# Two-layer recurrent, attention and mixture-of-experts forward pass over 256 tokens

A Trainium2 kernel in Tile, and a series of changes to it. Each change is traced through the code, then its result is given.

The kernel keeps 256 tokens of width 1024 in `xr` and adds four parts to it: a recurrent mixer, a dense feed-forward block, differential attention with a router, and eight experts of which each token uses two. In the mixer, generators such as `heads`, `chain` and `out_half` are advanced one `yield` at a time by the letters of `PLAN`, so independent work alternates on the engines. In the expert part, `onehot` and `gather` collect the tokens of an expert, `hidden` and `down` run its units, and `give_back` adds the weighted result into `xa`, which is stored to `out`. Expert weights come through a `Stream`, whose loads walk around the slots listed in `raws`. Tile orders each write and read of a tile, and a load into a used slot waits for the readers of the tile that it replaces.

## The inputs

The reference program's inputs, by name, type and shape:

~~~text
x: float32 [1, 256, 1024]
positions: int32 [1, 256]
e_ln_mix: float32 [1, 1024]
e_w_in: float32 [1, 1024, 2816]
e_conv_w: float32 [1, 4, 512]
e_conv_b: float32 [1, 512]
e_gate_a_w: float32 [1, 8, 64, 64]
e_gate_a_b: float32 [1, 512]
e_gate_x_w: float32 [1, 8, 64, 64]
e_gate_x_b: float32 [1, 512]
e_lru_lambda: float32 [1, 512]
e_shift_mu: float32 [1, 1792]
e_w0: float32 [1, 512]
e_w2: float32 [1, 64, 512]
e_a0: float32 [1, 512]
e_a2: float32 [1, 64, 512]
e_g2: float32 [1, 128, 512]
e_k_k: float32 [1, 512]
e_k_a: float32 [1, 512]
e_r_k: float32 [1, 8, 64]
e_gn_w: float32 [1, 512]
e_gn_b: float32 [1, 512]
e_w_out: float32 [1, 1024, 1024]
e_ln_ffn: float32 [1, 1024]
e_ffn_gate: float32 [1, 1024, 2816]
e_ffn_up: float32 [1, 1024, 2816]
e_ffn_down: float32 [1, 2816, 1024]
o_ln_mix: float32 [1, 1024]
o_w_qkv: float32 [1, 1024, 3072]
o_q_norm: float32 [1, 64]
o_k_norm: float32 [1, 64]
o_lambda_q1: float32 [1, 64]
o_lambda_k1: float32 [1, 64]
o_lambda_q2: float32 [1, 64]
o_lambda_k2: float32 [1, 64]
o_subln: float32 [1, 128]
o_w_o: float32 [1, 1024, 1024]
o_ln_ffn: float32 [1, 1024]
o_router: float32 [1, 1024, 8]
o_moe_gate: float32 [1, 8, 1024, 3584]
o_moe_up: float32 [1, 8, 1024, 3584]
o_moe_down: float32 [1, 8, 3584, 1024]
~~~

## The kernel

This version passes the check below. Parts that the changes do not touch are left out, as marked.

~~~python
import itertools
import math
from contextlib import ExitStack
import numpy as np
import concourse.bass as bass
import concourse.bacc as bacc
import concourse.tile as tile
from concourse import mybir
from concourse.bass_utils import run_bass_kernel_spmd
F32 = mybir.dt.float32
F32R = mybir.dt.float32r
I32 = mybir.dt.int32
U8 = mybir.dt.uint8
AF = mybir.ActivationFunctionType
ALU = mybir.AluOpType
AX = mybir.AxisListType
PSUM = bass.MemoryType.PSUM
D = 1024
T = 256
NE = 8
FFN = 2816
ED = 3584
LAMBDA_INIT = 0.8 - 0.6 * math.exp(-0.3)
RMS_EPS = 1e-6
GN_EPS = 64e-5
C_DECAY = math.exp(-0.5)
NEG = -1.0e30
CAP = 96
CAPS = (96, 96, 96, 96, 96, 64, 64, 64)
BATCHES = ((0,), (5, 1), (2, 6), (3, 4), (7,))
UNITS = (256, 256, 256, 128)
NR3 = 3
PC = {}
_n = 0
for _name, _w in (("ln0", 8), ("ln1", 8), ("ln2", 8), ("ln3", 8), ("mu", 14), ("w0", 4), ("a0", 4), ("k_k", 4),
                  ("k_a", 4), ("r_k", 4), ("gn_w", 4), ("gn_b", 4), ("cw", 16), ("cb", 4),
                  ("ba", 4), ("bx", 4), ("lam", 4), ("qg", 1), ("kg", 1), ("sub", 1)):
    PC[_name] = (_n, _w)
    _n += _w
NPC = _n
CF = {"ident": (0, 128), "blk2": (128, 2), "iota8": (130, 8), "freq": (138, 8), "su": (146, 128),
      "ones": (274, 128), "blk": (402, 128), "iota": (530, 128), "caus": (658, 256), "id32": (914, 32)}
NCF = 946
NCF0 = 146
LEVELS = (1, 2, 4, 8, 16)
NCI = 256 + 32 * len(LEVELS)
def _shape_constants():
    p = np.arange(128)[:, None]
    j = np.arange(128)[None, :]
    cf = np.zeros((128, NCF), np.float32)
    def put(name, v):
        a, w = CF[name]
        cf[:, a:a + w] = v
# ... lines 54 to 68 left out
    ci[:, 128:256] = p <= j
    r, j = p % 32, np.arange(32)[None, :]
    for n, b in enumerate(LEVELS):
        ci[:, 256 + 32 * n:288 + 32 * n] = (r // (2 * b) == j // (2 * b)) & (r % (2 * b) >= b) & (j % (2 * b) < b)
    return cf, ci
PLAN = "hhhhhhhhhhhhhhhhhhhhhhhhhaahhhhhhaahaahhaaahhhhhahhhbbbahhabhhhhhhbhaa0hb0h0hh0hhhhfbhcbbfhfbfb0fhfcfhfchhhhb0ffffhhchbcb1111hcfcc1fgchffhhfchf1hhccgcgg1hdgdf0ddddggfddgdfc2222gg2dd22ddd333ggff333f3ggggooooonoooN"
PLAN2 = "qqqqqqqqqQQQkkkQQqkqkqqQQ0QQQ0QQqQ1QQQQ1QK0v22QqqkKqqqqQk13KvKv2vvvVKK3vv4w45K3vV654VwyyxyozoV75V6vwVxV67VV7xVzozo"
K_ORDER = (0, 2, 1, 3, 4, 6, 5, 7)
NWARM = 8
def body(tc, I, out, stop=None):
    nc = tc.nc
    V, S, G, PE = nc.vector, nc.scalar, nc.gpsimd, nc.tensor
    with ExitStack() as ctx:
        def pool(st, name, bufs, **k):
            return st.enter_context(tc.tile_pool(name=name, bufs=bufs, reuse_waits="tile", **k))
# ... lines 84 to 87 left out
        xr = resid.tile([128, 2, D], F32, name="x")
        for t in range(2):
            nc.sync.dma_start(xr[:, t, :], I["x"][:, t, :])
        cf = consts.tile([128, NCF], F32, name="cf")
        pc = consts.tile([128, NPC], F32, name="pc")
        ci = consts.tile([128, NCI], U8, name="ci")
        nc.sync.dma_start(cf[:, :NCF0], I["cf"][:, :NCF0])
        def C(name):
            a, w = CF[name]
            return cf[:, a:a + w]
        def P(name, i=None):
            a, w = PC[name]
            return pc[:, a:a + w] if i is None else pc[:, a + i:a + i + 1]
        ident = C("ident")
        def split(hi, lo, src, E=V):
            S.activation(hi, src, AF.Copy)
            E.tensor_tensor(lo, src, hi.bitcast(F32), op=ALU.subtract)
        wps = [pool(ctx, "wp", 3)] * 3
        nw = [0]
        def load(src, n=2048):
            pl, tag = raws[nraw[0] % len(raws)]
            raw = pl.tile([128, 2048], F32, name="raw", tag=tag)
# ... lines 110 to 112 left out
        def hi_lo():
            pl = wps[nw[0] % len(wps)]
            nw[0] += 1
            w = pl.tile([128, 2, 1024], F32R, name="w")
            return w[:, 0], w[:, 1]
        def wsplit(raw, i):
            hi, lo = hi_lo()
            split(hi, lo, raw[:, i * 1024:(i + 1) * 1024])
            return hi, lo
        def wtile(src, parts, n=2048):
            raw = load(src, n)
            return [wsplit(raw, i) for i in range(parts)]
        class Stream:
            def __init__(self, srcs):
                self.srcs, self.raws, self.used = iter(srcs), [], 0
            def load_to(self, n):
                while len(self.raws) < n:
                    self.raws.append(load(next(self.srcs)))
            def next(self):
                self.used += 1
                self.load_to(self.used)
                return self.raws[self.used - 1]
        def mm(o, l, r, start=True, stop=True):
            PE.matmul(o, l, r, start=start, stop=stop, skip_group_check=True)
        def mm3(o, lh, rh, start, stop):
            mm(o, lh[0], rh[0], start, False)
            mm(o, lh[0], rh[1], False, False)
            mm(o, lh[1], rh[0], False, stop)
# ... lines 141 to 146 left out
        def rsqrt_steps(pl, x, n, name):
            y = pl.tile([128, n], I32, name=name + "y")
            t = pl.tile([128, n], F32, name=name + "t")
# ... lines 150 to 159 left out
        def result_of(g):
            while True:
                try:
                    next(g)
                except StopIteration as r:
                    return r.value
        def rsqrt(*a):
            return result_of(rsqrt_steps(*a))
        def x_part(hT, ps, tag, h, gain, ks=None):
            for k in (range(4 * h, 4 * h + 4, 2) if ks is None else ks):
                p = ps.tile([128, 2, T], F32, name=tag)
                for a in range(2):
                    for t in range(2):
                        PE.transpose(p[:, a, t * 128:(t + 1) * 128],
                                     xr[:, t, (k + a) * 128:(k + a + 1) * 128], ident)
                for a in range(2):
                    g = P(gain, k + a)
                    hi = hT[0][:, k + a, :]
                    if len(hT) == 1 and a == 1:
                        V.tensor_scalar(hi, p[:, a, :], g, None, op0=ALU.mult)
                        continue
                    S.activation(hi, p[:, a, :], AF.Copy, scale=g)
                    if len(hT) == 2:
                        V.scalar_tensor_tensor(hT[1][:, k + a, :], p[:, a, :], g, hi.bitcast(F32),
                                               op0=ALU.mult, op1=ALU.subtract)
        def sq_part(ss, h, junk):
            for t in range(2):
                S.activation(junk, xr[:, t, h * 512:(h + 1) * 512], AF.Square, accum_out=ss[:, h, t:t + 1])
        def rstd_steps(pl, ss, name):
            V.tensor_tensor(ss[:, 0, :], ss[:, 0, :], ss[:, 1, :], op=ALU.add)
            yield
            V.tensor_scalar(ss[:, 0, :], ss[:, 0, :], 1.0 / D, RMS_EPS, op0=ALU.mult, op1=ALU.add)
            yield
            return (yield from rsqrt_steps(pl, ss[:, 0, :], 2, name))
        def rstd(*a):
            return result_of(rstd_steps(*a))
        def add_half(acc, h):
            w = slice(h * 512, (h + 1) * 512)
            for t in range(2):
                V.tensor_tensor(xr[:, t, w], acc[t], xr[:, t, w], op=ALU.add)
        def tok_steps(acc, aT, ks, wt, start, stop):
            for n, k in enumerate(ks):
                hi, lo = wt[n // 2]
                w = slice((n % 2) * 512, (n % 2 + 1) * 512)
                for t in range(2):
                    tt = slice(t * 128, (t + 1) * 128)
                    mm3(acc[t], (aT[0][:, k, tt], aT[1][:, k, tt]), (hi[:, w], lo[:, w]),
                        start and n == 0, stop and n == len(ks) - 1)
                yield
        def tok_mm(*a):
            run(tok_steps(*a))
        def run(g):
            for _ in g:
                pass
        def seq(*gens):
            for g in gens:
                yield from g
# ... lines 217 to 220 left out
        def dump():
            nc.sync.dma_start(out.rearrange("(t p) d -> p t d", p=128), xr)
        hTp = pool(ctx, "hT", 1)
        def new_hT():
            return (hTp.tile([128, 8, T], F32R, name="hThi"), hTp.tile([128, 8, T], F32R, name="hTlo"))
        ssp = pool(ctx, "ssp", 2)
        with ExitStack() as st:
# ... lines 228 to 233 left out
            dp = one.tile([128, 72], F32, name="dp")
# ... lines 235 to 245 left out
            raw0 = raws[0][0].tile([128, 2048], F32, name="raw")
# ... lines 247 to 251 left out
            with tc.tile_pool(name="m_n", bufs=1) as tp:
                ss = ssp.tile([128, 2, 2], F32, name="ss")
                junk = tp.tile([128, 2, 512], F32, name="junk")
                xn = tp.tile([128, 2, D], F32, name="xn")
# ... lines 256 to 267 left out
                p = psw.tile([128, 128], F32, name="pw")
# ... lines 269 to 281 left out
                pk = [(psc if k % 2 else pse).tile([128, 2, T], F32, name="pc" if k % 2 else "pe") for k in range(4)]
# ... lines 283 to 304 left out
            def load_w(i):
                wq[i] = wtile(I["w_in"][i], 2)
            def proj(i):
# ... lines 308 to 310 left out
                p = psw.tile([128, T], F32, name="pw")
# ... lines 312 to 320 left out
            lora = one.tile([128, 3, 512], F32, name="lora")
            nc.sync.dma_start(lora, I["lora"])
            nc.sync.dma_start(cf[:, NCF0:], I["cf"][:, NCF0:])
            with tc.tile_pool(name="m_ci", bufs=1) as tp:
                ci32 = tp.tile([128, NCI], I32, name="ci32")
# ... lines 326 to 332 left out
            zero = one.tile([128, 128], F32, name="zero")
            V.memset(zero, 0.0)
            def shifted(dst, p, i):
                S.activation(dst, p, AF.Copy, scale=omu[:, i:i + 1])
                V.scalar_tensor_tensor(dst[:, 1:], p[:, :T - 1], P("mu", i), dst[:, 1:],
# ... lines 338 to 342 left out
            for i in range(4):
                t_ = ab.tile([128, 2, 2, 2, 2, 128], F32, name=f"AB{i}")
                G.memset(t_, 0.0)
                ABs.append(t_)
                t_ = ab.tile([128, 4, 128], F32, name=f"G{i}")
                G.memset(t_, 0.0)
                Gs.append(t_)
            for i in range(2):
                t_ = ab.tile([128, len(LEVELS), 4, 32], F32, name=f"X{i}")
# ... lines 352 to 354 left out
                t_ = ab.tile([64, 4, 64], F32, name=f"R64{i}")
# ... lines 356 to 371 left out
            wa = one.tile([128, T], F32, name="wa")
            xg = one.tile([128, T], F32, name="xg")
            def low_rank():
                p = [psw.tile([128, T], F32, name="pw") for _ in range(2)]
# ... lines 376 to 391 left out
            gw = one.tile([128, 2, 4, 128], F32, name="gw")
            yT = (one.tile([128, 8, T], F32R, name="yThi"), one.tile([128, 8, T], F32R, name="yTlo"))
            osb = one.tile([128, 2, 8, 64], F32, name="osb")
            mask = ci[:, 0:256][:, None, :].to_broadcast([128, 2, 256])
            st_ = [{} for _ in range(4)]
            def elem(hp):
                d = st_[hp]
                cs = slice(hp * 128, (hp + 1) * 128)
                k0 = wk.tile([128, T], F32, name="k0")
                shifted(k0, (yield from proj(2 + 3 * hp)), 6 + hp)
                r0 = wk.tile([128, T], F32, name="r0")
                shifted(r0, (yield from proj(3 + 3 * hp)), 2 + hp)
                v0 = wk.tile([128, T], F32, name="v0")
                shifted(v0, (yield from proj(4 + 3 * hp)), 10 + hp)
                pd = pse.tile([128, 2, T], F32, name="pe")
                mm(pd[:, 0, :], lora[:, 0, cs], wa)
                mm(pd[:, 1, :], lora[:, 1, cs], wa)
                ta = wk.tile([128, T], F32, name="ta", bufs=1)
                w = wk.tile([128, T], F32, name="tmp")
# ... lines 411 to 414 left out
                Wc = wk.tile([128, 2, 129], F32, name="Wc", bufs=1)
                Wi = wk.tile([128, 2, 128], F32, name="Wi", bufs=1)
                mid = wk.tile([128, 3], F32, name="mid", bufs=4)
# ... lines 418 to 426 left out
                sq = wk.tile([128, T], F32, name="tmp")
                S.activation(sq, k0, AF.Square, scale=P("k_k", hp))
                pn = pse.tile([128, 2, T], F32, name="pe")
# ... lines 430 to 432 left out
                kss = wk.tile([128, 4], F32, name="kss")
                V.tensor_scalar(kss, pn[:, 0, 0:4], 1e-24, None, op0=ALU.max)
                rn = rsqrt(wk, kss, 4, "kn")
                rnb = wk.tile([128, 4, 64], F32, name="rnb", bufs=1)
                S.activation(rnb, rn[:, :, None].to_broadcast([128, 4, 64]), AF.Copy)
                yield
                pn = pse.tile([128, 2, T], F32, name="pe")
# ... lines 440 to 442 left out
                kk = wk.tile([128, 2, 128], F32, name="kk", bufs=1)
# ... lines 444 to 446 left out
                ar = wk.tile([128, 2, 2, 128], F32, name="ar", bufs=4)
                V.scalar_tensor_tensor(ar[:, 0], kk, -1.0, Wc[:, :, 0:128], op0=ALU.mult, op1=ALU.mult)
                V.tensor_tensor(ar[:, 1], r0.rearrange("p (a b) -> p a b", a=2), Wc[:, :, 1:], op=ALU.mult)
                bw = wk.tile([128, 2, 128], F32, name="bw")
# ... lines 451 to 453 left out
                tk = wk.tile([128, T], F32, name="tmp")
                S.activation(tk, ta, AF.Identity, scale=kah[:, hp:hp + 1], bias=okah[:, hp:hp + 1])
                V.tensor_tensor(k0, k0, tk, op=ALU.mult)
                kw = wk.tile([128, 2, 128], F32, name="kw")
                V.tensor_tensor(kw, k0.rearrange("p (a b) -> p a b", a=2), Wi, op=ALU.mult)
                yield
                qb = wk.tile([128, T], F32, name="tmp")
                V.scalar_tensor_tensor(qb, r0, P("r_k", hp), k0, op0=ALU.mult, op1=ALU.mult)
                pb = pse.tile([128, 2, T], F32, name="pe")
                mm(pb[:, 0, :], C("blk"), qb)
                b_ = one.tile([128, T], F32, name=f"bon{hp}")
# ... lines 465 to 467 left out
            def ptile(hp):
                return psi[hp % 2].tile([128, 4, 128], F32, name="pi")
            def ctile():
                return psc.tile([128, 4, 128], F32, name="pc")
            def scores(hp):
                d = st_[hp]
                bw, kw, ar, v0 = d["bw"], d["kw"], d["ar"], d["v0"]
                AB = ABs[hp]
# ... lines 476 to 488 left out
                tok = ab.tile([128, 4, 128], F32, name="tok", bufs=4)
# ... lines 490 to 492 left out
            def inverse(hp):
# ... lines 494 to 496 left out
                def blk(i, n=32):
                    return slice(i * n, (i + 1) * n)
                def AT(c, rows, cols):
                    return ABs[hp][rows, 0, c // 2, c % 2, 0, cols]
# ... lines 501 to 506 left out
                R = None
                for n in range(nl):
                    Xp = blocks_mm(lambda c, b: AT(c, b, b), lambda c, b: id32[b] if n == 0 else R[b, c, :])
                    om = ci[:, 256 + 32 * n:288 + 32 * n][:, None, :].to_broadcast([128, 4, 32])
                    X = Xs[q][:, n]
# ... lines 512 to 515 left out
                    else:
                        Rp = blocks_mm(lambda c, b: Gm[b, c, :], lambda c, b: X[b, c, :])
                        R = wk.tile([128, 4, 32], F32, name=f"R{q}", bufs=1)
                        S.activation(R, Rp, AF.Copy)
                    Gm = wk.tile([128, 4, 32], F32, name=f"Gm{q}", bufs=1)
# ... lines 521 to 530 left out
                X = wk.tile([128, 4, 32], F32, name=f"R{q}", bufs=1)
# ... lines 532 to 547 left out
                X = wk.tile([128, 4, 64], F32, name=f"X64{q}", bufs=1)
# ... lines 549 to 555 left out
            def chain(hp):
                d = st_[hp]
                AB = ABs[hp]
                tok, ar, mid, Gf = d["tok"], d["ar"], d["mid"], Gs[hp]
                Sb = None
                for t in range(2):
# ... lines 562 to 568 left out
                    xs = wk.tile([128, 128], F32, name="xs", bufs=4)
# ... lines 570 to 575 left out
                    sa = wk.tile([128, 128], F32, name="sa", bufs=4)
# ... lines 577 to 579 left out
                    if t == 0:
                        mm(px[:, 2, :], tok[:, 3, :], vt, True, False)
                        mm(px[:, 2, :], tok[:, 2, :], sa, False, True)
                        Sb = wk.tile([128, 128], F32, name="Sb")
# ... lines 584 to 598 left out
            def gnorm(hp):
                o4 = osb[:, :, 2 * hp:2 * hp + 4, :]
                st8 = wk.tile([128, 2, 2, 4], F32, name="gst")
# ... lines 602 to 604 left out
                o2 = wk.tile([128, 2, 4, 64], F32, name="o2", bufs=1)
# ... lines 606 to 612 left out
                pg = pse.tile([128, 2, T], F32, name="pe")
# ... lines 614 to 617 left out
                pu = pse.tile([128, 2, T], F32, name="pe")
                for q in range(2):
                    mm(pu[:, q, :], lora[:, 2, (hp + q) * 128:(hp + q + 1) * 128], xg)
                for q in range(2):
                    hq = hp + q
                    y_ = wk.tile([128, T], F32, name="tmp")
# ... lines 624 to 627 left out
            hv_ = one.tile([128, 4, T], F32, name="hv")
            def lru(j):
                xc = wk.tile([128, T], F32, name="xc", bufs=1)
                tav = wk.tile([128, T], F32, name="tav", bufs=1)
                txv = wk.tile([128, T], F32, name="txv", bufs=1)
                av = wk.tile([128, T], F32, name="av", bufs=1)
# ... lines 634 to 639 left out
                pgt = psw.tile([128, 2, T], F32, name="pw")
# ... lines 641 to 646 left out
                a2 = wk.tile([128, T], F32, name="tmp2")
# ... lines 648 to 655 left out
            def lru_gate(*js):
              for j in js:
                p = yield from proj(18 + j)
                g2 = wk.tile([128, T], F32, name="tmp2")
# ... lines 660 to 666 left out
                yield
            hT1 = new_hT()
            ss1 = ssp.tile([128, 2, 2], F32, name="ss")
            def out_half(kh):
                for h in range(2):
                    pl_, tag = (psc, "pc") if h else (psw, "pw")
                    acc = [pl_.tile([128, 512], F32, name=tag) for _ in range(2)]
                    yield from tok_steps(acc, yT, range(4 * kh, 4 * kh + 4), wtile(I["w_out"][2 * h + kh], 2), True, True)
                    if kh == 1 and h == 1:
                        x_part(hT1, pse, "pe", 0, "ln1")
                    add_half(acc, h)
                    if kh == 1:
                        if h == 1:
                            x_part(hT1, pse, "pe", 1, "ln1")
                        sq_part(ss1, h, wk.tile([128, 512], F32, name="o2", bufs=1))
            ch = [chain(hp) for hp in range(4)]
            def heads():
                yield from low_rank()
                wt1.append(wsplit(raw1, 1))
                for hp in range(4):
                    yield from elem(hp)
                    yield from scores(hp)
                    if hp == 0:
                        nc.sync.dma_start(gw, I["gates"])
            def tail(g, name):
                yield from g
            def norm_of(hp):
                gnorm(hp)
                yield
# ... lines 696 to 705 left out
            def step(n):
# ... lines 707 to 709 left out
                if not over.issuperset(need):
                    return False
                if next(g, todo) is todo:
                    del todo[n]
                    return True
                used.append(n)
                cnt = used.count(n)
                if n == "h" and cnt in (24, 42, 60, 78):
                    over.add(f"h{cnt // 18 - 1}")
                elif n in "abcd" and cnt == 14:
                    over.add(f"i{'abcd'.index(n)}")
                elif n == "f" and cnt == 6:
                    over.add("l0")
                elif n == "g" and cnt == 16:
                    over.add("g3")
                elif n in "0123" and cnt == 7:
# ... lines 726 to 759 left out
        def expert_weights():
            def rows(m, r, u):
                per = 8 if m == "m_gu" else 4
                e = ranks[r]
                for i in range(per * u, per * u + (per if UNITS[u] == 256 else per // 2)):
                    yield I[m][e, i] if isinstance(e, int) else I[m][bass.ds(e, 1), i].rearrange("e p n -> (e p) n")
            last = None
            for r in itertools.chain(*BATCHES):
                for u in range(len(UNITS)):
                    yield from rows("m_gu", r, u)
                    if last:
                        yield from rows("m_down", *last)
                    last = r, u
            yield from rows("m_down", *last)
# ... lines 774 to 777 left out
        def tables():
            rows = tabp.tile([128, 5, 64], F32, name="rows")
            nc.scalar.dma_start(rows, I["rows"].broadcast_to([128, 5, 64]))
            posi = tabp.tile([128, 2], I32, name="posi")
            nc.scalar.dma_start(posi, I["pos"])
            posf = tabp.tile([128, 2], F32, name="posf")
            V.tensor_copy(posf, posi)
            ang = tabp.tile([128, 2, 8], F32, name="ang")
            for t in range(2):
                V.tensor_scalar(ang[:, t, :], C("freq"), posf[:, t:t + 1], None, op0=ALU.mult)
            rk = tabp.tile([128, 2, 8], F32, name="rk")
            MAGIC = 12582912.0
# ... lines 790 to 797 left out
            sn = tabp.tile([128, 2, 8], F32, name="sn")
            cn = tabp.tile([128, 2, 8], F32, name="cn")
# ... lines 800 to 803 left out
            tab = tabp.tile([128, 2, 4, 2, 8], F32, name="tab")
# ... lines 805 to 809 left out
            dots = tabp.tile([128, 2], F32, name="dots")
            for n in range(2):
                jk = tabp.tile([128, 64], F32, name="jk")
# ... lines 813 to 815 left out
            nlam = tabp.tile([128, 1], F32, name="nlam")
            V.tensor_tensor(nlam, dots[:, 1:2], dots[:, 0:1], op=ALU.subtract)
            V.tensor_scalar(nlam, nlam, LAMBDA_INIT, None, op0=ALU.subtract)
            subg = tabp.tile([128, 1], F32, name="subg")
            V.tensor_scalar(subg, P("sub"), 1.0 - LAMBDA_INIT, None, op0=ALU.mult)
            rt = tabp.tile([128, 8, NE], F32, name="rt")
# ... lines 822 to 826 left out
        comb = rout.tile([128, 2, NE], F32, name="comb")
        slot = rout.tile([128, 3, NE], F32, name="slot")
        comb2 = rout.tile([128, 2, NE], F32, name="comb2")
        slot2 = rout.tile([128, 3, NE], F32, name="slot2")
        key = rout.tile([128, NE], F32, name="key")
        key8 = rout.tile([128, NE], F32, name="key8")
        rank = rout.tile([128, NE], mybir.dt.uint32, name="rank")
        perm = rout.tile([128, NE, NE], F32, name="perm")
        pjk = rout.tile([128, 3, NE, NE], F32, name="pjk")
        cmax = rout.tile([128, 2], F32, name="cmax")
        cint = rout.tile([128, 1], I32, name="cint")
        m8 = rout.tile([128, 2, 8], F32, name="m8")
        i8 = rout.tile([128, 2, 8], mybir.dt.uint32, name="i8")
        f8 = rout.tile([128, 2, 8], F32, name="f8")
        o12 = rout.tile([128, 2, 2, NE], F32, name="o12")
        sel = rout.tile([128, 2, NE], F32R, name="sel")
        cr = rout.tile([128, 2, 128], F32R, name="cr")
        ge = rout.tile([128, 2, 2], F32, name="ge")
        with ExitStack() as st:
# ... lines 846 to 851 left out
            pr = pst.tile([128, 2, T], F32, name="pt")
            for t in range(2):
                mm(pr[:, 0, t * 128:(t + 1) * 128], rs[:, t:t + 1].to_broadcast([128, 128]), ident)
            rb = one.tile([128, T], F32, name="rb")
            S.activation(rb, pr[:, 0, :], AF.Copy)
            rb2 = rb[:, None, :].to_broadcast([128, 2, T])
            fT = (one.tile([128, 22, T], F32R, name="fThi"), one.tile([128, 22, T], F32R, name="fTlo"))
            def up(src):
                wt = wtile(src, 2)
                p = ps.tile([128, 2, T], F32, name="pu")
# ... lines 862 to 866 left out
                return p
            def down(acc, h, c):
                if c < 5:
                    wt = wtile(I["f_down"][h, c], 2)
                else:
                    wt = wtile(I["f_dtail"][h], 1, 1024)
                tok_mm(acc, fT, range(4 * c, min(4 * c + 4, 22)), wt, c == 0, c == 5)
            acc = [psa.tile([128, 512], F32, name=f"acc{t}") for t in range(2)]
            for j in range(11):
                pg = up(I["f_gate"][j])
                pu = up(I["f_up"][j])
                g = wk.tile([128, 2, T], F32, name="g")
                u = wk.tile([128, 2, T], F32, name="u")
# ... lines 880 to 889 left out
            ss2 = ssp.tile([128, 2, 2], F32, name="ss")
            for h in range(2):
                if h == 1:
                    acc = [psa.tile([128, 512], F32, name=f"acc{t}") for t in range(2)]
# ... lines 894 to 897 left out
                sq_part(ss2, h, wk.tile([128, 2, T], F32, name="u").rearrange("p a b -> p (a b)"))
        if stop == "ffn":
            return dump()
        with ExitStack() as st:
# ... lines 902 to 910 left out
            rs2 = ssp.tile([128, 2], F32, name="rs2")
            V.tensor_tensor(rs2, rs, rs, op=ALU.mult)
            V.tensor_scalar(rs2, rs2, 1.0 / 64, None, op0=ALU.mult)
            def qkv(j):
                pq = [psq.tile([128, 512], F32, name="pq") for _ in range(2)]
# ... lines 916 to 918 left out
            oT = (one.tile([128, 8, T], F32R, name="oThi"), one.tile([128, 8, T], F32R, name="oTlo"))
            qT = [one.tile([128, 8, T], F32, name="qT0")]
            qT.append(two.tile([128, 8, T], F32, name="qT1"))
            def late(n):
                return lp.tile([128, 512], F32, name=n)
            vs = two.tile([128, 2, D], F32, name="vs")
            caus = C("caus")
            def qk_in(hh, d):
                d["ss"] = ss = wk.tile([128, 2, 2, 8], F32, name="qss")
                d["qs"] = qs = raw5.tile([128, 2048], F32, name="raw").rearrange(
# ... lines 929 to 937 left out
            def qk_fin(hh, d):
# ... lines 939 to 946 left out
                for t in range(2):
# ... lines 948 to 950 left out
                    m = wk.tile([128, 4, 2, 8, 8], F32, name="rm", bufs=1)
# ... lines 952 to 957 left out
                    for q in range(2):
                        p = pss.tile([128, 4, 128], F32, name="pt")
# ... lines 960 to 972 left out
            def soft(h):
                mx = wk.tile([128, 4], F32, name="mx")
                sm = wk.tile([128, 4], F32, name="sm")
                s = wk.tile([128, 2, 384], F32, name="s")
                ps_ = [pss.tile([128, 384], F32, name="pt") for _ in range(2)]
# ... lines 978 to 1002 left out
                pt = ps.tile([128, 4, 128], F32, name="pa")
                for b in range(3):
                    PE.transpose(pt[:, b, :], s[:, 0, b * 128:(b + 1) * 128], ident)
                aTs[h] = aT = wk.tile([128, 3, 128], F32, name="aT", bufs=6)
                S.activation(aT, pt[:, 0:3, :], AF.Copy)
                yield
            def weigh(h0):
                po = pso.tile([128, 2, 2, 128], F32, name="po")
# ... lines 1011 to 1020 left out
                ss = wk.tile([128, 2, 2], F32, name="oss")
# ... lines 1022 to 1027 left out
                p = ps.tile([128, 2, 2, 128], F32, name="pa")
# ... lines 1029 to 1037 left out
            acc = [[None, None], [None, None]]
            def w_o(h, wt, kh, t, b0=0):
                tt = slice(t * 128, (t + 1) * 128)
                for b, (hi, lo) in enumerate(wt, b0):
# ... lines 1042 to 1045 left out
            def added(h, t):
                w = slice(h * 512, (h + 1) * 512)
                V.tensor_tensor(xr[:, t, w], acc[h][t], xr[:, t, w], op=ALU.add)
            def turned(h, t):
                p = pss.tile([128, 4, 128], F32, name="pt")
# ... lines 1051 to 1053 left out
            def logits(h, t):
                for k in range(4 * h, 4 * h + 4):
                    mm(pl[t][:, :NE], rT[:, k, t * 128:(t + 1) * 128], rt[:, k, :], k == 0, k == 7)
            def top2(t):
                V.max(m8[:, t, :], pl[t][:, :NE])
                yield
                V.max_index(i8[:, t, :], m8[:, t, :], pl[t][:, :NE])
                yield
                V.tensor_copy(f8[:, t, :], i8[:, t, :])
                yield
                V.tensor_tensor(o12[:, t], f8[:, t, 0:2, None].to_broadcast([128, 2, NE]),
                                C("iota8")[:, None, :].to_broadcast([128, 2, NE]), op=ALU.is_equal)
                yield
                V.tensor_tensor(sel[:, t, :], o12[:, t, 0], o12[:, t, 1], op=ALU.add)
                yield
                mm(pp[:, t, :], cr[:, 0, :], sel[:, t, :], t == 0, True)
                if t == 0:
                    mm(pp[:, 1, :], cr[:, 1, :], sel[:, 0, :], True, False)
                if t == 1:
                    for i in range(2):
                        mm(pp[:, 2, :], cr[:, 1, :], sel[:, i, :], i == 0, i == 1)
                V.scalar_tensor_tensor(slot[:, t, :], pp[:, t, :], 1.0, sel[:, t, :].bitcast(F32),
                                       op0=ALU.add, op1=ALU.mult)
                if t == 1:
                    V.tensor_copy(slot[:, 2, :], pp[:, 2, :])
            def squared(h, t):
                w = slice(h * 512, (h + 1) * 512)
                S.activation(late("qsq"), xr[:, t, w], AF.Square, accum_out=ss3[:, h, t:t + 1])
            def warm(n):
                p = ps.tile([128, 512], F32, name="pa")
                for _ in range(n):
                    mm(p, cr[:, 0, :], oT[0][:, 0:2, :])
# ... lines 1086 to 1095 left out
            def first_out():
                for h in range(2):
                    acc[h] = [psq.tile([128, 512], F32, name="pq") for _ in range(2)]
# ... lines 1099 to 1141 left out
            rT = one.tile([128, 8, T], F32, name="rT", tag="qT0")
            ss3 = ssp.tile([128, 2, 2], F32, name="ss")
            pp = pso.tile([128, 3, NE], F32, name="po")
            wt = [wtile(I["w_o"][2 * h + 1], 2) for h in range(2)]
            ms = ExitStack()
            ms.enter_context(tc.manual_schedule())
            a_ = nraw[0] % len(raws)
            raws = raws[a_:] + raws[:a_]
            raws = raws[:3] + [(raw5, "raw")] * 2 + [(hTp, "hThi"), (hTp, "hTlo")] + raws[3:]
            nraw[0] = 0
            W = Stream(expert_weights())
# ... lines 1153 to 1157 left out
            pl[0] = psq.tile([128, 512], F32, name="pq")
# ... lines 1159 to 1167 left out
            pl[1] = psq.tile([128, 512], F32, name="pq")
# ... lines 1169 to 1181 left out
            norm = rstd_steps(ssp, ss3, "rs")
            warm(2)
            logits(1, 1)
            warm(4)
            second = top2(1)
            for _ in range(5):
                next(second)
                next(norm)
            rs3 = result_of(norm)
            run(second)
            warm(6)
        if stop == "attn":
# ... lines 1194 to 1196 left out
        with ExitStack() as st:
            wk = pool(st, "e_wk", 2)
            raws = raws + [(wps[0], "w")] * 3 + [(wps[3], "w")] + [(pool(st, "raw3", NR3), "raw")] * NR3
            psg = pool(st, "e_psg", 1, space=PSUM)
            psd = pool(st, "e_psd", 1, space=PSUM)
            ps = pool(st, "e_ps", 3, space=PSUM)
            xa = wk.tile([128, 2, D], F32, name="xa", bufs=1)
            ln3 = P("ln3")
            def ranking():
                V.scalar_tensor_tensor(key, slot[:, 2, :], 8.0, C("iota8"), op0=ALU.mult, op1=ALU.subtract)
                V.memset(key[:, 0:1], 1.0e6)
                V.max(key8, key)
                V.max_index(rank, key8, key)
                V.tensor_copy(key8, rank)
                V.tensor_tensor(perm, key8[:, :, None].to_broadcast([128, NE, NE]),
                                C("iota8")[:, None, :].to_broadcast([128, NE, NE]), op=ALU.is_equal)
                ordered(slot2, slot, 3)
            def read_ranks():
                for r in range(1, NE):
                    ranks[r] = nc.values_load(rank[0:1, r:r + 1].bitcast(I32), engines=[mybir.EngineType.SP],
                                              min_val=0, max_val=NE - 1)
            def ordered(dst, src, n):
                V.tensor_tensor(pjk[:, :n], src[:, :, None, :].to_broadcast([128, n, NE, NE]),
                                perm[:, None, :, :].to_broadcast([128, n, NE, NE]), op=ALU.mult)
                V.tensor_reduce(dst, pjk[:, :n], axis=AX.X, op=ALU.add)
            def onehot(batch, caps, base):
                n = sum(caps)
                oh = wk.tile([128, 2, 2 * CAP], F32, name="oh", bufs=2)
                ohs = wk.tile([128, 2, 2 * CAP], F32, name="ohs", bufs=1)
                for t in range(2):
                    o = 0
                    for r, cap in zip(batch, caps):
                        sl = (slot2 if ranked else slot)[:, t, r:r + 1]
                        iot = C("iota")[:, :cap]
                        if base is not None:
                            V.tensor_scalar(oh[:, t, o:o + cap], iot, float(base + CAPS[r]), sl, op0=ALU.add,
                                            op1=ALU.is_equal)
                        else:
                            V.tensor_scalar(oh[:, t, o:o + cap], iot, sl, None, op0=ALU.is_equal)
                        o += cap
                    V.tensor_scalar(ohs[:, t, :n], oh[:, t, :n], rs3[:, t:t + 1], None, op0=ALU.mult)
                return oh, ohs
            def gather(xg, ohs, k, n):
                p = ps.tile([128, 2, 2 * CAP], F32, name="pt")
                for i in range(2):
                    for t in range(2):
                        mm(p[:, i, :n], xr[:, t, (k + i) * 128:(k + i + 1) * 128], ohs[:, t, :n], t == 0, t == 1)
                S.activation(xg[:, k, :n], p[:, 0, :n], AF.Copy, scale=ln3[:, k:k + 1])
                V.tensor_scalar(xg[:, k + 1, :n], p[:, 1, :n], ln3[:, k + 1:k + 2], None, op0=ALU.mult)
            def back(oT, oh, caps):
                p = ps.tile([128, 2, 2, 128], F32, name="pt")
                o = 0
                for a, cap in enumerate(caps):
                    for t in range(2):
                        PE.transpose(p[:cap, a, t, :], oh[:, t, o:o + cap], ident)
                    S.activation(oT[:cap, a], p[:cap, a], AF.Copy)
                    if cap == 64:
                        V.tensor_copy(oT[64:128, a], p[:64, a])
                    o += cap
            def hidden(W, G, n, xs):
                p = psg.tile([128, 3, 512], F32, name="gu")
                per = 256 // n
                for k in range(8):
                    if k % per == 0:
                        w = W.next()
                    for g in range(G):
                        for c in range(4):
                            o = (k % per * 4 + c) * 2 * n
                            mm(p[32 * c:32 * c + 32, g, :2 * n], xs(k, g), w[:, o:o + 2 * n], k == 0, k == 7)
                sg = wk.tile([128, 3, 256], F32, name="sg", bufs=1)
                S.activation(sg[:, :G, :n], p[:, :G, :n], AF.Silu)
                V.tensor_tensor(sg[:, :G, :n], p[:, :G, n:2 * n], sg[:, :G, :n], op=ALU.mult)
                return sg
            def turn(sg, G, n):
                hT = wk.tile([128, 3, 256], F32, name="hT")
                for g in range(G):
                    V.transpose(hT[:, g, :n], sg[:, g, :n])
                return hT
            DOWN = {3: ([(g, g, 0, 512, 0, 0, 1) for g in range(3)],
                        [(3, 0, 768, 256, 0, 0, 1), (3, 1, 768, 256, 0, 256, 0)] +
                        [(g, g, 512, 256, 1, 0, 1) for g in range(3)] + [(3, 2, 768, 256, 1, 0, 1)]),
                    2: tuple([(2 * c + g, g, 512 * h + 256 * c, 256, 0, 256 * h, 1 - h)
                              for c in range(2) for g in range(2)] for h in range(2))}
            def down(W, dn, hT, G, n, first, last):
                def products(i, w, o, ps_):
                    for cg, g, a, wd, b, at, fresh in ps_:
                        a = o + (a if not last else a % 512)
                        mm(dn[32 * cg:32 * cg + 32, b, at:at + wd], hT[:, g, 32 * i:32 * i + 32], w[:, a:a + wd],
                           first and i == 0 and bool(fresh), last and i == n // 32 - 1)
                if last and G == 2:
                    for h in range(2):
                        w = W.next()
                        for i in range(n // 32):
                            products(i, w, i * 512, DOWN[G][h])
                elif last:
                    w = [W.next(), W.next()]
                    for i in range(n // 32):
                        for h in range(2):
                            products(i, w[h], i * 512, DOWN[G][h])
                else:
                    for i in range(n // 32):
                        if i % 2 == 0:
                            w = W.next()
                        products(i, w, i % 2 * 1024, DOWN[G][0] + DOWN[G][1])
            def give_back(r, a, dn, G, oT, fresh, done):
                n = 32 * G
                yh = wk.tile([128, D], F32R, name="yh", bufs=1)
                yl = yh[64:] if G == 2 else wk.tile([128, D], F32R, name="yl", bufs=1)
                for h in range(2):
                    if G == 2:
                        parts = [(0, 64, 512 * h + 256 * c, 256, dn[64 * c:64 * c + 64, 0, 256 * h:256 * h + 256])
                                 for c in range(2)]
                    elif h == 0:
                        parts = [(0, 96, 0, 512, dn[:96, 0, :])]
                    else:
                        parts = [(0, 96, 512, 256, dn[:96, 1, :256])] + \
                            [(32 * g, 32, 768, 256, dn[96:128, g // 2, g % 2 * 256:(g % 2 + 1) * 256]) for g in range(3)]
                    for p0, np_, c0, wd, src in parts:
                        cs = slice(c0, c0 + wd)
                        split(yh[p0:p0 + np_, cs], yl[p0:p0 + np_, cs], src)
                def give(h, t):
                    w = slice(h * 512, (h + 1) * 512)
                    p = ps.tile([128, 512], F32, name="pt")
                    if G == 2:
                        mm(p, oT[:, a, t, :], yh[:, w])
                    else:
                        for v in (yh, yl):
                            mm(p, oT[:n, a, t, :], v[:n, w], v is yh, v is yl)
                    V.scalar_tensor_tensor(xa[:, t, w], p, comb2[:, t, r:r + 1], (xr if fresh else xa)[:, t, w],
                                           op0=ALU.mult, op1=ALU.add)
                    if done:
                        nc.sync.dma_start(out[t * 128:(t + 1) * 128, w], xa[:, t, w])
                return [lambda h=h, t=t: give(h, t) for h in range(2) for t in range(2)]
            def experts(base, W, first=None, second=None):
                def caps_of(batch):
                    return [CAPS[r] if base is None else CAP for r in batch]
                def new_batch(b):
                    caps = caps_of(BATCHES[b])
                    oh, ohs = onehot(BATCHES[b], caps, base)
                    xg = wk.tile([128, 8, 2 * CAP], F32, name="xg")
                    oT = wk.tile([128, 2, 2, 128], F32R, name="ohT", bufs=3)
                    return xg, oT, [lambda k=k: gather(xg, ohs, k, sum(caps)) for k in range(0, 8, 2)] + \
                        [lambda: back(oT, oh, caps)]
                xg, oT, todo = new_batch(0)
                for f in todo[:4]:
                    f()
                later, todo = todo[4:], []
                if first:
                    first()
                last = None
                for b, batch in enumerate(BATCHES):
                    for a, r in enumerate(batch):
                        caps = caps_of(batch)
                        G, at = caps[a] // 32, sum(caps[:a])
                        more = []
                        if a == len(batch) - 1 and b < len(BATCHES) - 1:
                            nxg, noT, more = new_batch(b + 1)
                            more, later = more[:2] + later + more[2:], []
                        def xs(k, g):
                            return xg[:, k, at + 32 * g:at + 32 * g + 32]
                        for u, n in enumerate(UNITS):
                            sg = hidden(W, G, n, xs)
                            if last:
                                lr, la, lG, lu, lhT, ldn, loT = last
                                down(W, ldn, lhT, lG, UNITS[lu], lu == 0, lu == len(UNITS) - 1)
                                if lu == len(UNITS) - 1:
                                    todo += give_back(lr, la, ldn, lG, loT, lr == 0 and base is None, False)
                            if u == 0:
                                dn = psd.tile([128, 2, 512], F32, name="dn")
                            last = r, a, G, u, turn(sg, G, n), dn, oT
                            if second and u == 1:
                                second()
                                second = None
                            if u in (0, 3):
                                for f in more[:3 if u == 0 else None]:
# ... lines 1372 to 1398 left out
            def first():
                nonlocal ranked
                ranking()
                ranked = True
                W.load_to(len(raws))
                token_weights()
# ... lines 1405 to 1410 left out
def _pack(inputs):
    f = {k: np.asarray(v) for k, v in inputs.items()}
    cf, ci = _shape_constants()
    A = {"cf": cf, "ci": ci}
    def cols(v):
        return v.reshape(-1, 128).T
    def blocks(w, nk, width):
        R, Cc = w.shape[-2:]
        lead = w.shape[:-2]
        n = len(lead)
        w = w.reshape(lead + (R // (128 * nk), nk, 128, Cc // width, width))
        w = w.transpose(tuple(range(n)) + (n + 3, n, n + 2, n + 1, n + 4))
        return np.ascontiguousarray(w).reshape(lead + (Cc // width * (R // (128 * nk)), 128, nk * width))
    def pairs(w):
        Cc = w.shape[1]
        w = w.reshape(8, 128, Cc // 256, 2, 128).transpose(2, 1, 3, 0, 4)
        return np.ascontiguousarray(w).reshape(Cc // 256, 128, 2048)
# ... lines 1428 to 1445 left out
    for a, n in ((0, 256), (1024, 256), (2048, 256), (3072, 128)):
        w = np.stack([f[k][0][..., a:a + 4 * n].reshape(NE, 8, 128, 4, n) for k in ("o_moe_gate", "o_moe_up")], axis=4)
        gu.append(w.reshape(NE, 8, 128, 8 * n) if n == 256 else
                  w.reshape(NE, 4, 2, 128, 1024).transpose(0, 1, 3, 2, 4).reshape(NE, 4, 128, 2048))
    A["m_gu"] = np.ascontiguousarray(np.concatenate(gu, axis=1))
    w = f["o_moe_down"][0]
    parts = []
    for a, n in ((0, 256), (1024, 256), (2048, 256), (3072, 128)):
        v = w[:, a:a + 4 * n].reshape(NE, 4, n // 32, 32, D).transpose(0, 2, 1, 3, 4)
        if n == 256:
            v = v.reshape(NE, 4, 2, 128, D).transpose(0, 1, 3, 2, 4)
        else:
            v = v.reshape(NE, 4, 128, 2, 512).transpose(0, 3, 2, 1, 4)
        parts.append(v.reshape(NE, n // 64, 128, 2 * D))
    A["m_down"] = np.ascontiguousarray(np.concatenate(parts, axis=1))
    A["router"] = np.ascontiguousarray(f["o_router"][0].reshape(8, 128, NE).transpose(1, 0, 2))
    pcv = np.zeros((128, NPC), np.float32)
    def put(name, v):
        a, n = PC[name]
        pcv[:, a:a + n] = v.reshape(128, n)
    put("ln0", cols(f["e_ln_mix"][0]))
    put("ln1", cols(f["e_ln_ffn"][0]))
    put("ln2", cols(f["o_ln_mix"][0]))
    put("ln3", cols(f["o_ln_ffn"][0]))
    mu = f["e_shift_mu"][0]
    put("mu", cols(np.concatenate([mu[1536:1792], mu[:1536]])))
    for n, k in (("w0", "e_w0"), ("a0", "e_a0"), ("k_k", "e_k_k"), ("k_a", "e_k_a"), ("r_k", "e_r_k"),
                 ("gn_w", "e_gn_w"), ("gn_b", "e_gn_b"), ("cw", "e_conv_w"), ("cb", "e_conv_b"),
                 ("ba", "e_gate_a_b"), ("bx", "e_gate_x_b"), ("lam", "e_lru_lambda"), ("sub", "o_subln")):
        put(n, cols(f[k][0].reshape(-1)))
    for n, k in (("qg", "o_q_norm"), ("kg", "o_k_norm")):
# ... lines 1477 to 1498 left out
def kernel(**inputs):
    A = _pack(inputs)
    nc = bacc.Bacc("TRN2", target_bir_lowering=False, num_devices=1)
    I = {k: nc.dram_tensor(k, v.shape, mybir.dt.from_np(v.dtype), kind="ExternalInput").ap() for k, v in A.items()}
    o = nc.dram_tensor("out_0_dram", (T, D), F32, kind="ExternalOutput").ap()
# ... lines 1504 to 1508 left out
~~~

## The check

Each version is built for the chip and then run in the instruction-level simulator with its race detector on. The run must end, and the outputs must be finite and agree with the reference within bounds. A version can fail by a data race (a PSUM bank conflict among them), a semaphore race, a deadlock, NaN or inf, wrong values, a read of memory that it has not written, or a refusal by the build. The simulator fills memory that was never written with NaN and refuses most reads of bytes that still belong to an earlier tile. Tile gives a tile its slot at its first write; tiles of one tag take their slots in the order in which the code first writes them, while other ready work may be reordered; a deadlock over slots is found when the kernel is built.

## Change 1, to the kernel above

~~~diff
--- before.py
+++ after.py
@@ -1146,8 +1146,7 @@
             ms = ExitStack()
             ms.enter_context(tc.manual_schedule())
             a_ = nraw[0] % len(raws)
-            raws = raws[a_:] + raws[:a_]
-            raws = raws[:3] + [(raw5, "raw")] * 2 + [(hTp, "hThi"), (hTp, "hTlo")] + raws[3:]
+            raws = [(raw5, "raw")] * 2 + raws[a_:] + raws[:a_] + [(hTp, "hThi"), (hTp, "hTlo")]
             nraw[0] = 0
             W = Stream(expert_weights())
             W.load_to(11)
~~~

The change reorders the `raws` ring that the expert weight stream fills, putting the two `raw5` slots first, the rotated earlier slots next and `hThi` and `hTlo` last. Two things are to be checked: whether every load issued by `W.load_to(11)` gets its slot without waiting on work ordered behind it, and whether later ring turns reuse each slot only after its last reader.

`nraw[0] = 0` follows the new list and `load` picks `raws[nraw[0] % len(raws)]`, so loads 0 and 1 go to `raw5` and the next ones to the rotated list, which begins at `a_`, the entry due next. Each load asks for `[128, 2048]` F32, 8192 bytes a partition; an `hThi` or `hTlo` tile, `[128, 8, T]` with T = 256, has the same 8192. The new list has as many entries as the old one, under which the same eleven loads passed, so none of them laps another. The tiles replaced belong to the attention part, such as `qs` in `raw5`, and the `w_o` splits are traced in `wtile` above `W.load_to(11)`. A circle would need that work to read a stream tile, and these leave through `W.next()`, called by `hidden` and `down` in the scope opened afterwards. No load waits on work that needs it.

`Stream.next` loads only up to `used`, so a lap later the replaced tile was handed out a whole ring earlier. `hidden` finishes a tile's matmuls before its next `W.next()`, and `down` holds at most two. The expert ring has at least 4 + 4 + 3 = 11 entries. Each reused slot therefore waits for matmuls already traced, which need only earlier loads.

Verdict: it passes the check.

Result: the version passed the check.

## Change 2, on top of change 1

~~~diff
--- before.py
+++ after.py
@@ -29,7 +29,7 @@
 CAPS = (96, 96, 96, 96, 96, 64, 64, 64)
 BATCHES = ((0,), (5, 1), (2, 6), (3, 4), (7,))
 UNITS = (256, 256, 256, 128)
-NR3 = 3
+NR3 = 2
 PC = {}
 _n = 0
 for _name, _w in (("ln0", 8), ("ln1", 8), ("ln2", 8), ("ln3", 8), ("mu", 14), ("w0", 4), ("a0", 4), ("k_k", 4),
@@ -71,7 +71,7 @@
     for n, b in enumerate(LEVELS):
         ci[:, 256 + 32 * n:288 + 32 * n] = (r // (2 * b) == j // (2 * b)) & (r % (2 * b) >= b) & (j % (2 * b) < b)
     return cf, ci
-PLAN = "hhhhhhhhhhhhhhhhhhhhhhhhhaahhhhhhaahaahhaaahhhhhahhhbbbahhabhhhhhhbhaa0hb0h0hh0hhhhfbhcbbfhfbfb0fhfcfhfchhhhb0ffffhhchbcb1111hcfcc1fgchffhhfchf1hhccgcgg1hdgdf0ddddggfddgdfc2222gg2dd22ddd333ggff333f3ggggooooonoooN"
+PLAN = "hhhhhhhhhhhhhhhhhhhhhhhhaahhhhhhaahaahhaaahhhhahhhbbbahhabhhhhhhbhaa0hb0h0h0hhhhfbhcbbfhfbfb0fhfcfhfchhhhb0ffffhhchbcb1111hcfcc1fgchhfffchf1hhccgcgg1hdgdf0ddddggfddgdfc2222gg2dd22ddd333ggff333f3ggggooooonoooN"
 PLAN2 = "qqqqqqqqqQQQkkkQQqkqkqqQQ0QQQ0QQqQ1QQQQ1QK0v22QqqkKqqqqQk13KvKv2vvvVKK3vv4w45K3vV654VwyyxyozoV75V6vwVxV67VV7xVzozo"
 K_ORDER = (0, 2, 1, 3, 4, 6, 5, 7)
 NWARM = 8
@@ -435,7 +435,6 @@
                 rn = rsqrt(wk, kss, 4, "kn")
                 rnb = wk.tile([128, 4, 64], F32, name="rnb", bufs=1)
                 S.activation(rnb, rn[:, :, None].to_broadcast([128, 4, 64]), AF.Copy)
-                yield
                 pn = pse.tile([128, 2, T], F32, name="pe")
                 for t in range(2):
                     mm(pn[:, 0, t * 128:(t + 1) * 128],
@@ -669,15 +668,11 @@
             ss1 = ssp.tile([128, 2, 2], F32, name="ss")
             def out_half(kh):
                 for h in range(2):
-                    pl_, tag = (psc, "pc") if h else (psw, "pw")
-                    acc = [pl_.tile([128, 512], F32, name=tag) for _ in range(2)]
+                    acc = [psw.tile([128, 512], F32, name="pw") for _ in range(2)]
                     yield from tok_steps(acc, yT, range(4 * kh, 4 * kh + 4), wtile(I["w_out"][2 * h + kh], 2), True, True)
-                    if kh == 1 and h == 1:
-                        x_part(hT1, pse, "pe", 0, "ln1")
                     add_half(acc, h)
                     if kh == 1:
-                        if h == 1:
-                            x_part(hT1, pse, "pe", 1, "ln1")
+                        x_part(hT1, pse, "pe", h, "ln1")
                         sq_part(ss1, h, wk.tile([128, 512], F32, name="o2", bufs=1))
             ch = [chain(hp) for hp in range(4)]
             def heads():
@@ -714,8 +709,8 @@
                     return True
                 used.append(n)
                 cnt = used.count(n)
-                if n == "h" and cnt in (24, 42, 60, 78):
-                    over.add(f"h{cnt // 18 - 1}")
+                if n == "h" and cnt in (23, 40, 57, 74):
+                    over.add(f"h{cnt // 17 - 1}")
                 elif n in "abcd" and cnt == 14:
                     over.add(f"i{'abcd'.index(n)}")
                 elif n == "f" and cnt == 6:
@@ -1181,14 +1176,14 @@
             norm = rstd_steps(ssp, ss3, "rs")
             warm(2)
             logits(1, 1)
-            warm(4)
+            warm(2)
             second = top2(1)
             for _ in range(5):
                 next(second)
                 next(norm)
             rs3 = result_of(norm)
             run(second)
-            warm(6)
+            warm(2)
         if stop == "attn":
             ms.close()
             return dump()
~~~

The change sets `NR3` to 2, removes a yield from `elem` with matching edits to `PLAN` and the "h" counts, puts both halves of `out_half` in `psw`, and shortens two `warm` calls. Two things are to be checked: whether the new counts mark the true end of each head's `scores`, and whether the `pw` slots can serve all four `out_half` accumulator pairs without a circular wait.

`step` does one `next` per letter and counts it in `used`; `heads` runs `elem(hp)` and `scores(hp)` for four heads. The version it starts from marks their ends at 24, 42, 60 and 78. The removed `yield` stands in no loop of `elem`, so each head loses one step: 24 - 1, 42 - 2, 60 - 3 and 78 - 4 give 23, 40, 57 and 74. `cnt // 17` is then 1, 2, 3 and 4, so the names are still `h0` to `h3`. Tile orders `rnb` and `pn` by their tiles, so the lost pause changes no dependency.

One `out_half` pair is two `[128, 512]` F32 tiles of 2048 bytes, a bank each. The h = 0 pair already held two `pw` tiles open together, so two slots exist. Every letter of `PLAN` but `o`, `n` and `N` stands before the first `o`, so the `pw` tiles that `proj` and `lru` take come earlier. Each trip finishes `tok_steps`, then `add_half(acc, h)` reads both tiles, and only then does the next pair get its first write. That write waits for adds that need only earlier matmuls. `x_part` follows `add_half` of its own half, so it transposes finished columns. The expert ring loses one `raw3` entry and keeps at least 4 + 4 + 2 = 10, more than the two tiles that `down` holds.

Verdict: it passes the check.

Result: the version passed the check.

## Change 3, on top of change 2

~~~diff
--- before.py
+++ after.py
@@ -29,12 +29,12 @@
 CAPS = (96, 96, 96, 96, 96, 64, 64, 64)
 BATCHES = ((0,), (5, 1), (2, 6), (3, 4), (7,))
 UNITS = (256, 256, 256, 128)
-NR3 = 2
+NR3 = 3
 PC = {}
 _n = 0
 for _name, _w in (("ln0", 8), ("ln1", 8), ("ln2", 8), ("ln3", 8), ("mu", 14), ("w0", 4), ("a0", 4), ("k_k", 4),
                   ("k_a", 4), ("r_k", 4), ("gn_w", 4), ("gn_b", 4), ("cw", 16), ("cb", 4),
-                  ("ba", 4), ("bx", 4), ("lam", 4), ("qg", 1), ("kg", 1), ("sub", 1)):
+                  ("ba", 4), ("bx", 4), ("lam", 4), ("qg", 1), ("kg", 1), ("sub", 1), ("ln3t", 8)):
     PC[_name] = (_n, _w)
     _n += _w
 NPC = _n
@@ -1230,13 +1230,16 @@
                         o += cap
                     V.tensor_scalar(ohs[:, t, :n], oh[:, t, :n], rs3[:, t:t + 1], None, op0=ALU.mult)
                 return oh, ohs
-            def gather(xg, ohs, k, n):
-                p = ps.tile([128, 2, 2 * CAP], F32, name="pt")
-                for i in range(2):
+            def gather(xg, ohs, gs):
+                p = ps.tile([128, 2, 256], F32, name="pt")
+                for i, g in enumerate(gs):
                     for t in range(2):
-                        mm(p[:, i, :n], xr[:, t, (k + i) * 128:(k + i + 1) * 128], ohs[:, t, :n], t == 0, t == 1)
-                S.activation(xg[:, k, :n], p[:, 0, :n], AF.Copy, scale=ln3[:, k:k + 1])
-                V.tensor_scalar(xg[:, k + 1, :n], p[:, 1, :n], ln3[:, k + 1:k + 2], None, op0=ALU.mult)
+                        for c in range(4):
+                            mm(p[32 * c:32 * c + 32, i, :], ohs[:, t, 32 * g:32 * g + 32],
+                               xr[:, t, 256 * c:256 * c + 256], t == 0, t == 1)
+                    V.transpose(xg[:, g], p[:, i, :])
+                    xv = xg[:, g].rearrange("p (k s) -> p k s", s=32)
+                    V.tensor_tensor(xv, xv, ln3[:, :, None].to_broadcast([128, 8, 32]), op=ALU.mult)
             def back(oT, oh, caps):
                 p = ps.tile([128, 2, 2, 128], F32, name="pt")
                 o = 0
@@ -1327,14 +1330,14 @@
                 def new_batch(b):
                     caps = caps_of(BATCHES[b])
                     oh, ohs = onehot(BATCHES[b], caps, base)
-                    xg = wk.tile([128, 8, 2 * CAP], F32, name="xg")
+                    xg = wk.tile([128, 2 * CAP // 32, 256], F32, name="xg")
                     oT = wk.tile([128, 2, 2, 128], F32R, name="ohT", bufs=3)
-                    return xg, oT, [lambda k=k: gather(xg, ohs, k, sum(caps)) for k in range(0, 8, 2)] + \
-                        [lambda: back(oT, oh, caps)]
+                    return xg, oT, [lambda g=g: gather(xg, ohs, range(g, min(g + 2, sum(caps) // 32)))
+                                    for g in range(0, sum(caps) // 32, 2)] + [lambda: back(oT, oh, caps)]
                 xg, oT, todo = new_batch(0)
-                for f in todo[:4]:
+                for f in todo[:-1]:
                     f()
-                later, todo = todo[4:], []
+                later, todo = todo[-1:], []
                 if first:
                     first()
                 last = None
@@ -1347,7 +1350,7 @@
                             nxg, noT, more = new_batch(b + 1)
                             more, later = more[:2] + later + more[2:], []
                         def xs(k, g):
-                            return xg[:, k, at + 32 * g:at + 32 * g + 32]
+                            return xg[:, at // 32 + g, 32 * k:32 * k + 32]
                         for u, n in enumerate(UNITS):
                             sg = hidden(W, G, n, xs)
                             if last:
@@ -1438,7 +1441,8 @@
     A["w_o"] = blocks(f["o_w_o"][0], 4, 512)
     gu = []
     for a, n in ((0, 256), (1024, 256), (2048, 256), (3072, 128)):
-        w = np.stack([f[k][0][..., a:a + 4 * n].reshape(NE, 8, 128, 4, n) for k in ("o_moe_gate", "o_moe_up")], axis=4)
+        w = np.stack([f[k][0][..., a:a + 4 * n].reshape(NE, 4, 8, 32, 4, n).transpose(0, 2, 1, 3, 4, 5)
+                      .reshape(NE, 8, 128, 4, n) for k in ("o_moe_gate", "o_moe_up")], axis=4)
         gu.append(w.reshape(NE, 8, 128, 8 * n) if n == 256 else
                   w.reshape(NE, 4, 2, 128, 1024).transpose(0, 1, 3, 2, 4).reshape(NE, 4, 128, 2048))
     A["m_gu"] = np.ascontiguousarray(np.concatenate(gu, axis=1))
@@ -1461,6 +1465,7 @@
     put("ln1", cols(f["e_ln_ffn"][0]))
     put("ln2", cols(f["o_ln_mix"][0]))
     put("ln3", cols(f["o_ln_ffn"][0]))
+    put("ln3t", f["o_ln_ffn"][0].reshape(4, 8, 32).transpose(0, 2, 1))
     mu = f["e_shift_mu"][0]
     put("mu", cols(np.concatenate([mu[1536:1792], mu[:1536]])))
     for n, k in (("w0", "e_w0"), ("a0", "e_a0"), ("k_k", "e_k_k"), ("k_a", "e_k_a"), ("r_k", "e_r_k"),
~~~

The change rebuilds `gather` to form token-major products and turn them with `V.transpose`, gives `xg` a new layout, permutes `m_gu`, adds `ln3t` columns and sets `NR3` to 3. Two things are to be checked: whether the rows of `m_gu` follow the feature order of `xg`, and whether the columns read through `ln3` hold the gain of the feature at each partition and block.

Each matmul in `gather` puts slot s and feature 256c + j at `p[32 * c + s, i, j]`, and `V.transpose` turns every 32×32 block in place. Partition 32c + q, column 32k + s of `xg[:, g]` thus holds feature 256c + 32k + q. The `m_gu` reshape splits a feature as (4, 8, 32), and `transpose(0, 2, 1, 3, 4, 5)` puts it at block k, partition 32c + q. The weight rows follow `xg`.

`ln3 = P("ln3")` is left as it was, and `put("ln3", cols(...))` stores `v.reshape(-1, 128).T`: column k, partition p holds the gain of feature 128k + p. The `V.tensor_tensor` on `xv` therefore multiplies feature 256c + 32k + q by gain 128k + 32c + q. These are equal only where 96k = 224c, at c = k = 0 and at c = 3, k = 7, which is 64 of 1024 features. At partition 32, block 0, feature 256 gets gain 32. The correctly ordered `ln3t` columns are packed and never read. `hidden` then contracts wrongly scaled inputs, and the error passes through `down` and `give_back` into `xa` and `out`: finite but wrong values.

Verdict: it gives wrong values.

Result: the version gave wrong values.

~~~text
output 0 (1, 256, 1024): relative error 3.147e-02 (under 2e-2 is asked for); farthest at (0, 4, 90): -0.4550659656524658 for -2.4108781814575195
~~~
